# A change to a kernel

A Trainium2 kernel in raw Bass. Each change is traced through the code before it is run; then its result is given, and at the end why.

## The inputs

From the reference program:

~~~python
D_MODEL = 1024
BATCH = 1
SEQ = 128
DEPTH = 1
DEC_BATCH = 1
DEC_SEQ = 1024
PAST_LEN = 128
GRID_W = 64
MLA_HEADS = 8
QK_NOPE = 64
QK_ROPE = 32
V_DIM = 64
Q_LORA = 384
KV_LORA = 256
ROPE_BASE = 10000.0
Q_BLOCK = 128
HG_HEADS = 4
HG_DK = 128
HG_DV = 128
HG_WIDTH = HG_HEADS * HG_DV
HG_CHUNK = 16
D_FF = 2816
CONV_W = 3
EPS = 1e-6
IN_SPLITS = [Q_LORA, KV_LORA, QK_ROPE,
             HG_HEADS * HG_DK,
             HG_HEADS * HG_DK,
             HG_HEADS * HG_DK,
             HG_WIDTH,
             HG_WIDTH,
             D_MODEL,
             D_MODEL]
D_IN = sum(IN_SPLITS)
kernel_name = 'mla_hgrn2_convglu_prefix_diffusion_step'
_drawn_inputs = setup_inputs
def setup_inputs(seed: int = 0) -> dict:
    key = jax.random.key(seed)
    ks = iter(jax.random.split(key, 40))
    def nrm(shape, scale):
        return jax.random.normal(next(ks), shape, jnp.float32) * scale
    def gain(shape):
        return 1.0 + nrm(shape, 0.02)
    D = D_MODEL
    return {
        'x_prompt': nrm((BATCH, SEQ, D), 1.0),
        'x_sample': nrm((DEC_BATCH, DEC_SEQ, D), 1.0),
        'cache_ckv': nrm((DEC_BATCH, DEPTH, PAST_LEN, KV_LORA), 1.0),
        'cache_krope': nrm((DEC_BATCH, DEPTH, PAST_LEN, QK_ROPE), 1.0),
        'state_hgrn_fwd': nrm((DEC_BATCH, DEPTH, HG_HEADS, HG_DK, HG_DV), 0.3),
        'state_hgrn_bwd': nrm((DEC_BATCH, DEPTH, HG_HEADS, HG_DK, HG_DV), 0.3),
        'c': nrm((DEC_BATCH, D), 1.0),
        'c_ctx': nrm((D,), 1.0),
        'w_mod': nrm((DEPTH, D, 6 * D), D ** -0.5),
        'b_mod': nrm((DEPTH, 6 * D), 0.01),
        'g_mix': gain((DEPTH, D)),
        'w_in': nrm((DEPTH, D, D_IN), D ** -0.5),
        'g_q': gain((DEPTH, Q_LORA)),
        'w_uq': nrm((DEPTH, Q_LORA, MLA_HEADS * (QK_NOPE + QK_ROPE)), Q_LORA ** -0.5),
        'g_kv': gain((DEPTH, KV_LORA)),
        'w_ukv': nrm((DEPTH, KV_LORA, MLA_HEADS * (QK_NOPE + V_DIM)), KV_LORA ** -0.5),
        'w_mla_o': nrm((DEPTH, MLA_HEADS * V_DIM, D), (MLA_HEADS * V_DIM) ** -0.5),
        'lb_param': nrm((DEPTH + 1, 2, HG_HEADS * HG_DK), 0.5),
        'g_hg': gain((DEPTH, HG_WIDTH)),
        'w_hg_o': nrm((DEPTH, HG_WIDTH, D), HG_WIDTH ** -0.5),
        'w_out': nrm((DEPTH, D, D), D ** -0.5),
        'g_ffn': gain((DEPTH, D)),
        'w_ffn_in': nrm((DEPTH, D, 2 * D_FF), D ** -0.5),
        'conv_w': nrm((DEPTH, CONV_W, D_FF), CONV_W ** -0.5),
        'conv_b': nrm((DEPTH, D_FF), 0.01),
        'w_ffn_out': nrm((DEPTH, D_FF, D), D_FF ** -0.5),
        'g_final': gain((D,)),
    }
def setup_inputs(seed=0):
    import zlib
    import numpy as np
    out = dict(_drawn_inputs(seed))
    spreads = {}
    factors = {'cache_ckv': 8.0,
     'cache_krope': 8.0,
     'state_hgrn_fwd': 49.656,
     'state_hgrn_bwd': 49.599,
     'b_mod': 3.693,
     'g_mix': 3.286,
     'g_q': 8.0,
     'g_kv': 8.585,
     'g_hg': 8.0,
     'g_ffn': 4.082,
     'conv_b': 36.405,
     'g_final': 7.73}
    for name, (base, spread) in spreads.items():
        noise = np.random.default_rng([zlib.crc32(name.encode()), seed]).standard_normal(out[name].shape)
        drawn = base * np.exp(spread * noise) if base else spread * noise
        out[name] = jnp.asarray(drawn.astype(out[name].dtype))
    for name, factor in factors.items():
        out[name] = (out[name] * factor).astype(out[name].dtype)
    return out
~~~

## The kernel

This version passes the check below. Parts that the changes do not touch are left out, as marked.

~~~python
import numpy as np
import concourse.bass as bass
from concourse import mybir
from contextlib import ExitStack
F32 = mybir.dt.float32
F32R = mybir.dt.float32r
I32 = mybir.dt.int32
ACT = mybir.ActivationFunctionType
ALU = mybir.AluOpType
AX = mybir.AxisListType
P = 128
D = 1024
KD = D // P
TL, TC = 1024, 128
NT = TL + TC
TILES = NT // P
CH, NCH = 384, 3
# ... lines 18 to 37 left out
    at, out = 0, {}
# ... lines 39 to 44 left out
class Arena:
    def __init__(self, nc, offset):
        self.nc, self.at = nc, offset
    def __call__(self, name, shape, dtype=F32):
        size = int(np.prod(shape[1:])) * 4
        t = self.nc.alloc_sbuf_tensor_at(name, list(shape), dtype, offset=self.at)
        self.at += (size + 31) // 32 * 32
        return t
class Signals:
    def __init__(self, nc, ctx, prefix):
        self.nc, self.prefix, self.all = nc, prefix, []
        ctx.callback(self.clear)
    def __call__(self, name):
        self.all.append(self.nc.alloc_semaphore(f"{self.prefix}_{name}"))
        return self.all[-1]
    def clear(self):
        self.nc.clear_and_free_semaphores(self.all)
# ... lines 62 to 64 left out
class WeightStream:
    def __init__(self, nc, arena, sems, tag):
        self.nc = nc
        self.raw = [arena(f"{tag}_w_raw{s}", [P, KD, P]) for s in range(2)]
        self.hi = [arena(f"{tag}_w_hi{s}", [P, KD, P], F32R) for s in range(2)]
        self.lo = [arena(f"{tag}_w_lo{s}", [P, KD, P], F32R) for s in range(2)]
        self.loaded = [sems(f"w_loaded{s}") for s in range(2)]
        self.hi_ready = sems("w_hi_ready")
        self.lo_ready = sems("w_lo_ready")
        self.used = sems("w_used")
    def load(self, sp, c, s, pairs, free=True):
# ... lines 76 to 90 left out
def gemm_chunk(pe, psum, w_hi, w_lo, x_hi, x_lo, kts, before=None):
# ... lines 92 to 103 left out
class Norm:
    def __init__(self, arena, sems, tag, cst, kts, width, rb=None):
        self.cst, self.kts, self.width = cst, kts, width
        self.sq = [arena(f"{tag}_sq{i}", [P, NT]) for i in range(2)]
        self.acc = arena(f"{tag}_acc", [P, NT])
        self.stat = arena(f"{tag}_stat", [P, CH])
        self.rb = arena(f"{tag}_rb", [P, NT]) if rb is None else rb
        self.sq_ready = sems(f"{tag}_sq_ready")
        self.acc_ready = sems(f"{tag}_acc_ready")
        self.sums_ready = sems(f"{tag}_sums_ready")
        self.std_ready = sems(f"{tag}_std_ready")
        self.rstd_ready = sems(f"{tag}_rstd_ready")
        self.rbp_ready = sems(f"{tag}_rbp_ready")
        self.rb_ready = sems(f"{tag}_rb_ready")
# ... lines 118 to 147 left out
    def act_broadcast(self, act, psum3):
        act.wait_ge(self.rbp_ready, 1)
        act.activation(tok3(self.rb[:, :]), psum3[:, 0:NCH, 0:CH], ACT.Copy).then_inc(self.rb_ready, 1)
class Constants:
    def __init__(self, arena):
        self.ident = arena("ident", [P, P])
        self.ones = arena("ones", [P, P])
        self.eps = arena("eps", [P, 8])
        self.cols_a = arena("cols_a", [P, NA])
        self.cols_b = arena("cols_b", [P, NB])
        self.mod = arena("mod", [P, 48, 2])
        self.gain_mix = arena("gain_mix", [P, KD, 2])
        self.gain_ffn = arena("gain_ffn", [P, KD, 2])
        self.lb = arena("lb", [P, 8])
        self.lb1 = arena("lb1", [P, 8])
# ... lines 163 to 172 left out
class LowRank:
    def __init__(self, nc, offset):
        keep = Arena(nc, offset)
        self.q_at = offset
        self.qn_hi, self.qn_lo = keep("qn_hi", [P, 3, NT], F32R), keep("qn_lo", [P, 3, NT], F32R)
        self.c_hi, self.c_lo = keep("ckv_hi", [P, 2, NK], F32R), keep("ckv_lo", [P, 2, NK], F32R)
        self.k_at = keep.at
        self.k_hi = [keep(f"k_hi{e}", [P, NK], F32R) for e in range(2)]
        self.k_lo = [keep(f"k_lo{e}", [P, NK], F32R) for e in range(2)]
        self.rope = keep("rope", [P, NT])
        self.end = keep.at
        self.pqkv = keep("pqkv", [P, 5, NT])
        self.rb_q = Arena(nc, keep.at)("rb_q", [P, NT])
        self.pkr, self.key = keep("pkr", [P, NT]), keep("key", [P, NK])
        self.out_ckv, self.out_kr = keep("out_ckv", [P, KVL]), keep("out_kr", [P, ROPE])
        self.sig_at = keep.at
H_STREAMS = (("f", 1), ("b", 2), ("v", 3), ("q", 0), ("o", 4))
GATE_CHUNKS = 2 * KD
LOW_CHUNKS = (("kv", 0), ("kv", 1), ("kr", 0), ("pq", 0), ("pq", 1), ("pq", 2))
def chunk_order():
    heads = [[(kind, h) for kind, _ in H_STREAMS] for h in range(HH)]
    gates = [("g", n) for n in range(GATE_CHUNKS)]
# ... lines 195 to 198 left out
CHUNKS = chunk_order()
TOTAL = len(CHUNKS)
SLOTS = NCH * TOTAL
# ... lines 202 to 206 left out
def slot_kind(s):
    return CHUNKS[s // NCH][0]
# ... lines 209 to 212 left out
        if slot_kind(s) in ("q", "o", "g"):
# ... lines 214 to 220 left out
SIG_RING = 3
SIG_USE = sigmoid_uses()
# ... lines 223 to 225 left out
        if slot_kind(s) in BY_DVE_KINDS:
# ... lines 227 to 236 left out
    at = {s: [] for s in range(SLOTS)}
# ... lines 238 to 281 left out
def sibling_view(t, first, n, b):
    base = t[:, 0, first:first + n]
    return bass.AP(base.tensor, base.offset, [base.ap[0], [2 * b, n // (2 * b)], [NT + b, 2], [1, b]])
def halves(t, plane, g, b):
    v = t[:, plane, g * CH:(g + 1) * CH].rearrange("p (n h b) -> p n h b", h=2, b=b)
    return v[:, :, 0, :], v[:, :, 1, :]
def block_totals(t, plane, g, b):
    n = CH // (2 * b)
# ... lines 290 to 293 left out
QK = KD // QUARTERS
TAKEN_BY_ACT = (5, 11, 17)
# ... lines 296 to 302 stand in the diff
        first = Arena(nc, base)
        x_rows = [first(f"x_rows{t}", [P, D]) for t in range(TILES)]
        assert first.at <= base + KD * NT * 4
        first = Arena(nc, base + KD * NT * 4)
# ... lines 307 to 310 left out
        assert first.at <= base + 2 * KD * NT * 4
        first = Arena(nc, upper)
# ... lines 313 to 337 left out
        orow = Arena(nc, rows_at)("ostat", [P, CH])
        lbt = early("lbt", [P, 24])
        assert early.at <= low.sig_at - 2 * NT * 4 - KD * 32 * 4
        over = Arena(nc, early_end)
        w_mod = [over(f"s2_w_mod{i}", [P, KD, 512]) for i in range(2)]
        w2_hi = Arena(nc, early_end - NT * 4)("w_chunk2_hi", [P, KD, P], F32R)
        w2_lo = over("w_chunk2_lo", [P, KD, P], F32R)
        assert first_end <= over.at - KD * P * 4 and over.at <= w_mod_end
        k_tok = Arena(nc, early_end)("k_tok", [P, 2, TILES, P])
        osq = kd
        sigt = [Arena(nc, low.sig_at + i * CH * 4)(f"sig{i}", [P, CH]) for i in range(SIG_RING)]
        pqkv, pkr, key, rope = low.pqkv, low.pkr, low.key, low.rope
        norm_kv = Norm(Arena(nc, low.q_at), sems, "nkv", cst, 2, KVL)
        norm_q = Norm(Arena(nc, low.q_at), sems, "nq", cst, 3, QL, low.rb_q)
        small = Arena(nc, low.q_at + 5 * NT * 4)
        ckv_rows, kr_rows = small("ckv_rows", [P, KVL]), small("kr_rows", [P, 96])
        ckv_t = small("ckv_t", [P, 2, PAST])
# ... lines 355 to 361 stand in the diff
        cc_clear, silu_ready, cc_ready, lb_exp, lb_step = sems("cc_clear"), sems("silu_ready"), sems("cc_ready"), sems("lb_exp"), sems("lb_step")
        x_loaded, sq_done, x_std, x_rstd = [sems(f"x_loaded{t}") for t in range(TILES)], sems("x_sq"), sems("x_std"), sems("x_rstd")
        xs_ready, xt_ps = sems("x_scaling_ready"), sems("x_transposed")
# ... lines 365 to 367 left out
        h_y, h_hi_ready, h_lo_ready = sems("h_y"), sems("h_hi_ready"), sems("h_lo_ready")
# ... lines 369 to 422 left out
        with nc.Block() as block:
            @block.sync
            def _(sp):
                def load(c):
                    s = c % 2
                    if CHUNKS[c][0] == "kr":
# ... lines 429 to 436 left out
                                 .rearrange("(k p) n -> p k n", p=P)).then_inc(wm_loaded[n % 2], 16)
                def store_gate(s):
# ... lines 439 to 444 stand in the diff
                def item(kind, h):
                    if kind == "L" and h == 0:
# ... lines 447 to 462 left out
                    if kind == "up_load":
                        sp.wait_ge(q_split_done, 1)
                        sp.wait_ge(ckv_out_t, 1)
                        sp.dma_start(up.raw[:, :, :], io["w_ukv"].rearrange("(k p) n -> p k n", p=P)).then_inc(up_loaded, 16)
# ... lines 467 to 484 left out
                for s in range(SLOTS):
# ... lines 486 to 494 left out
                    if s > 0 and slot_kind(s - 1) == "g":
# ... lines 496 to 505 left out
                    if s == LOW_FIRST + 16:
                        sp.wait_ge(outs, 1)
                        sp.dma_start(io["new_krope"], out_kr[:, :]).then_inc(stored, 16)
# ... lines 509 to 516 stand in the diff
                sp.wait_ge(stored, 32)
            @block.tensor
            def _(pe):
                def product(s, k, n):
                    c, j = divmod(s, NCH)
                    wx, hx = ((0, h_hi), (0, h_lo), (1, h_hi))[n]
                    return pe.matmul(slot_bank(s), weights(c)[wx][:, k, :], hx[:, k, j * CH:(j + 1) * CH],
# ... lines 524 to 528 left out
                def x_tile(t):
                    pe.wait_ge(xs_ready, t + 1)
# ... lines 531 to 564 left out
                def first_chunks(k):
                    if k == 0:
                        x_t_done(pe)
                    pe.wait_ge(h_lo_ready, k + 1)
# ... lines 569 to 606 left out
                def item(kind, h, lv):
# ... lines 608 to 611 left out
                    if kind == "T":
# ... lines 613 to 616 left out
                        pe.wait_ge(by_act, FREED[NCH * CHUNKS.index(("v", h)) + NCH - 1][1])
# ... lines 618 to 623 left out
                    if kind == "L":
                        for g in range(3):
                            n = 3 * lv + g
                            if lv == 0:
                                if g == 0:
                                    pe.wait_ge(kd_ready, h + 1)
                                    pe.wait_ge(f_step, 3 * h + 3)
                                    pe.wait_ge(by_dve, FREED[NCH * CHUNKS.index(("q", h)) + NCH - 1][1])
# ... lines 632 to 767 left out
            def _(act):
# ... lines 769 to 783 left out
                def evict(s):
# ... lines 785 to 799 left out
                    else:
                        u, before, stores = SIG_USE[s]
                        if before is not None:
                            if slot_kind(before) == "g":
                                act.wait_ge(g_stored[u % SIG_RING], 16 * (stores - (kind == "g")))
# ... lines 805 to 946 left out
            def _(pool):
                def item(kind, h, lv):
# ... lines 949 to 953 left out
                    if kind == "K":
# ... lines 955 to 965 left out
                        for g in range(3):
# ... lines 967 to 969 left out
                            lower, _ = halves(kk, 0, g, b)
                            _, of_upper = block_totals(tot[lv - 1], 0, g, b)
                            pool.tensor_tensor(lower, lower, of_upper, ALU.mult)
                            _, upper = halves(kk, 1, g, b)
                            of_lower, _ = block_totals(tot[lv - 1], 1, g, b)
# ... lines 975 to 1011 left out
            def _(dve):
                def evict(s):
# ... lines 1014 to 1016 left out
                    if kind == "q":
                        u, _, _ = SIG_USE[s]
# ... lines 1019 to 1022 left out
                    elif kind == "o":
                        u, _, _ = SIG_USE[s]
# ... lines 1025 to 1040 left out
                def item(kind, h, lv):
# ... lines 1042 to 1062 left out
                    if kind == "L":
# ... lines 1064 to 1068 left out
                        for g in range(3):
# ... lines 1070 to 1080 left out
                            lower, _ = halves(qd, 0, g, b)
                            _, of_upper = block_totals(tot[lv - 1], 1, g, b)
                            dve.tensor_tensor(lower, lower, of_upper, ALU.mult)
                            _, upper = halves(qd, 1, g, b)
                            of_lower, _ = block_totals(tot[lv - 1], 0, g, b)
# ... lines 1086 to 1110 left out
                    if kind == "O":
                        for g in range(3):
                            cols = slice(g * CH, (g + 1) * CH)
                            dve.wait_ge(osq_ready, 3 * h + g + 1)
                            if g == 0:
                                dve.wait_ge(by_dve, FREED[NCH * CHUNKS.index(("o", h)) + NCH - 1][1])
# ... lines 1117 to 1180 left out
                def x_scale(t):
# ... lines 1182 to 1186 left out
                    dve.tensor_scalar(scaling[t % 3][:, :], cst.ident[:, :], rstat[:, 2, t:t + 1], None, ALU.mult).then_inc(xs_ready, 1)
# ... lines 1188 to 1209 left out
                def affine(k):
                    if k >= 2:
                        dve.wait_ge(h_lo_ready, k - 1)
# ... lines 1213 to 1216 left out
                def split_h(k):
                    dve.wait_ge(h_hi_ready, k + 1)
                    dve.tensor_tensor(h_lo[:, k, :], y[k % 2][:, :], h_hi[:, k, :], ALU.subtract).then_inc(h_lo_ready, 1)
# ... lines 1220 to 1291 left out
class HeadTops:
    def __init__(self, sems, low, cst, q_hi, tops, maxima, mx_hi, mx_lo, banks, order):
        self.low, self.cst, self.banks = low, cst, banks
        self.q_hi, self.tops, self.maxima, self.mx_hi, self.mx_lo = q_hi, tops, maxima, mx_hi, mx_lo
        self.order = order
        self.at = {item: n for n, item in enumerate(order)}
        self.full, self.taken = sems("tops_full"), sems("tops_taken")
        self.max_step, self.mx_hi_ready, self.mx_lo_ready = sems("max_step"), sems("mx_hi_ready"), sems("mx_lo_ready")
    def pe(self, pe, h, kind, u):
# ... lines 1301 to 1303 left out
        ps, low, q = self.banks[n % 2], self.low, self.q_hi[h % 2]
# ... lines 1305 to 1348 left out
class UpWeights:
    def __init__(self, nc, offset):
        arena = Arena(nc, offset)
        self.raw = arena("ukv_raw", [P, 2, D])
        self.k_hi, self.k_lo = arena("uk_hi", [P, 2, 512], F32R), arena("uk_lo", [P, 2, 512], F32R)
        self.v_hi, self.v_lo = arena("uv_hi", [P, 2, 512], F32R), arena("uv_lo", [P, 2, 512], F32R)
        self.end = arena.at
# ... lines 1356 to 1365 left out
class MergeHome:
    def __init__(self, nc, below, upper, end):
        kb = KD // 2
        late = Arena(nc, below)
        self.y = [late(f"merge_y{i}", [P, NT]) for i in range(2)]
        self.den = [late(f"o_den{i}", [P, NT]) for i in range(2)]
        self.wo_raw = [late("wo_raw_m0", [P, D])]
        self.den9, self.rden9 = late("den9_last", [P, TILES]), late("rden9_last", [P, TILES])
        assert late.at <= upper
        here = Arena(nc, upper)
        self.rows = [here(f"o_rows{i}", [P, NT]) for i in range(2)]
        self.w_raw = [here(f"s6_w_raw{s}", [P, kb, P]) for s in range(2)]
        self.w_hi = [here(f"s6_w_hi{s}", [P, kb, P], F32R) for s in range(2)]
        self.w_lo = [here(f"s6_w_lo{s}", [P, kb, P], F32R) for s in range(2)]
        self.gates = [here(f"merge_gates{i}", [P, NT]) for i in range(2)]
        self.ready_end = here.at
        mla_hi, mla_lo = here("mla_hi", [P, kb, NT], F32R), here("mla_lo", [P, kb, NT], F32R)
        self.wo_raw.append(here("wo_raw_m1", [P, D]))
        assert here.at <= end
        last = Arena(nc, end)
        self.x_hi = [last("hg_hi", [P, kb, NT], F32R), mla_hi]
        self.x_lo = [last("hg_lo", [P, kb, NT], F32R), mla_lo]
        assert last.at <= HIGH
        top = Arena(nc, HIGH - 32 - kb * 2 * D * 4)
        self.wo_hi = [top(f"wo_hi{k}", [P, D], F32R) for k in range(kb)]
        self.wo_lo = [top(f"wo_lo{k}", [P, D], F32R) for k in range(kb)]
        self.top = HIGH - 32 - kb * 2 * D * 4
def stage_attention(nc, io, cst, sems, psum, lower, more, low, up, home):
    sems.prefix = "s4"
    X_HEAD = 3
    x_loaded, x_hi_ready, x_lo_ready = [sems(f"x_loaded{i}") for i in range(2)], sems("x_hi_ready"), sems("x_lo_ready")
    w_loaded, w_hi_ready, w_lo_ready, g_loaded = sems("w_loaded"), sems("w_hi_ready"), sems("w_lo_ready"), sems("g_loaded")
    assert home.ready_end <= low.k_at
    vst_hi = [more(f"vst_hi{i}", [P, 512], F32R) for i in range(3)]
    vst_lo = [more(f"vst_lo{i}", [P, 512], F32R) for i in range(3)]
    v_uses = [len(range(i, 10, V_RING)) for i in range(V_RING)]
    q_at = lower.at
    q_hi = [lower(f"q_hi{e}", [P, NT], F32R) for e in range(2)]
    q_lo = [lower(f"q_lo{e}", [P, NT], F32R) for e in range(2)]
    qf = lower("qf", [P, NT])
    v_hi, v_lo = [None, None], [None, None]
    v_hi[0], v_lo[0] = lower("v_hi0", [P, 10, P], F32R), lower("v_lo0", [P, 10, P], F32R)
    tops, maxima = lower("att_tops", [P, 8, 3]), lower("att_maxima", [P, TILES])
    mx_hi, mx_lo = lower("mx_hi", [P, P], F32R), lower("mx_lo", [P, P], F32R)
    den9, rden9 = [lower(f"den9_{i}", [P, TILES]) for i in range(2)], [lower(f"rden9_{i}", [P, TILES]) for i in range(2)]
# ... lines 1411 to 1433 left out
    top = HeadTops(sems, low, cst, q_hi, tops, maxima, mx_hi, mx_lo, ps_m, tops_order)
# ... lines 1435 to 1460 left out
    def walk(unit, item):
# ... lines 1462 to 1480 left out
        for h in range(HEADS):
            for kind, u in HEAD_ITEMS:
# ... lines 1483 to 1496 left out
                        item("S", u - 10, h + 1)
                else:
                    item(kind, u, h)
    def sync(sp):
        sp.dma_start(uq_raw[:, :, :], io["w_uq"].rearrange("(k p) n -> p k n", p=P)).then_inc(uq_loaded, 16)
        def unit(kind, x, u):
            n = B_AT[kind, x, u]
            if kind == "k" and u == 2:
                sp.wait_ge(u_dve, n + 1)
                for name, src in (("k_hi", kst_hi), ("k_lo", kst_lo)):
# ... lines 1507 to 1566 left out
        def load_merge(k):
            if k == 0:
                sp.wait_ge(u_full, len(B_UNITS))
            if k < KD // 2:
                if k >= 2:
                    sp.wait_ge(x_lo_ready, k - 1)
                sp.dma_start(home.rows[k % 2][:, :], io["o_hg"][k * P:(k + 1) * P, :]).then_inc(x_loaded[k % 2], 16)
                return
            w = io["w_hg_o"].rearrange("(k p) n -> p k n", p=P)
            for c in range(2):
                sp.dma_start(home.w_raw[c][:, :, :], w[:, :, c * P:(c + 1) * P]).then_inc(w_loaded, 16)
            for c in range(2):
                sp.dma_start(home.gates[c][:, :], io["gates"][(KD + c) * P:(KD + c + 1) * P, :]).then_inc(g_loaded, 16)
        def store(h):
            sp.wait_ge(o_read, 2 * h + 2)
            sp.dma_start(io["o_mla"][h * P:(h + 1) * P, :], o_raw[h % 2][:, :]).then_inc(o_stored[h % 2], 16)
        walk(unit, item)
    def tensor(pe):
# ... lines 1585 to 1608 left out
        def item(kind, u, h):
# ... lines 1610 to 1617 left out
            if kind == "S":
# ... lines 1619 to 1627 left out
                parts = ((low.k_hi, q_hi), (low.k_hi, q_lo), (low.k_lo, q_hi))
# ... lines 1629 to 1638 left out
            if kind == "V":
# ... lines 1640 to 1654 left out
                parts = ((v_hi, p_hi), (v_hi, p_lo), (v_lo, p_hi))
# ... lines 1656 to 1665 left out
    def scalar(act):
# ... lines 1667 to 1709 left out
        def item(kind, u, h):
# ... lines 1711 to 1744 left out
            if kind == "X" and u < KD // 2:
# ... lines 1746 to 1749 left out
                act.activation(home.x_hi[0][:, u, :], home.rows[u % 2][:, :], ACT.Copy).then_inc(x_hi_ready, 1)
            if kind == "X" and u == KD // 2:
                act.wait_ge(w_loaded, 32)
                for c in range(2):
                    act.activation(home.w_hi[c][:, :, :], home.w_raw[c][:, :, :], ACT.Copy).then_inc(w_hi_ready, 1)
# ... lines 1755 to 1861 left out
def stage_merge(nc, io, cst, sems, psum, home, m_hi, m_lo, partial, att):
    sems.prefix = "s6"
    KB = KD // 2
    x_hi, x_lo, w_raw, w_hi, w_lo = home.x_hi, home.x_lo, home.w_raw, home.w_hi, home.w_lo
    rows, den, gates, y = home.rows, home.den, home.gates, home.y
    wo_loaded, wo_hi_ready, wo_lo_ready = [sems(f"wo_loaded{i}") for i in range(2)], sems("wo_hi_ready"), sems("wo_lo_ready")
    psum = [psum[:, 4 * i:4 * i + 4, :] for i in range(2)]
# ... lines 1869 to 1877 left out
    def sync(sp):
# ... lines 1879 to 1885 left out
        def load_gate(c):
# ... lines 1887 to 1889 left out
            sp.dma_start(gates[c % 2][:, :], io["gates"][at:at + P, :]).then_inc(g_loaded[c % 2], 16)
# ... lines 1891 to 1901 left out
        def load_wo(k):
            if k >= 2:
                sp.wait_ge(wo_lo_ready, k - 1)
            sp.dma_start(home.wo_raw[k % 2][:, :], io["w_out"][k * P:(k + 1) * P, :]).then_inc(wo_loaded[k % 2], 16)
# ... lines 1906 to 1911 left out
        at = (HEADS - 1) * P
        sp.dma_start(home.den9[:, :], io["o_mla"][at:at + 1, :].rearrange("o (p n) -> (o p) n", n=TILES)).then_inc(last_loaded, 16)
# ... lines 1914 to 1929 left out
    def scalar(act):
# ... lines 1931 to 1937 left out
        def split_wo(k):
            act.wait_ge(wo_loaded[k % 2], 16 * (k // 2 + 1))
            act.wait_ge(bank_ps, 3 * KD)
            act.activation(home.wo_hi[k][:, :], home.wo_raw[k % 2][:, :], ACT.Copy).then_inc(wo_hi_ready, 1)
# ... lines 1942 to 1991 left out
    def vector(dve):
# ... lines 1993 to 1999 left out
        def split_wo(k):
            dve.wait_ge(wo_hi_ready, k + 1)
            dve.tensor_tensor(home.wo_lo[k][:, :], home.wo_raw[k % 2][:, :], home.wo_hi[k][:, :], ALU.subtract).then_inc(wo_lo_ready, 1)
        def gate_chunk(c):
# ... lines 2004 to 2008 left out
            for j in range(NCH):
# ... lines 2010 to 2012 left out
                dve.tensor_tensor(dst, psum[c % 2][:, j, 0:CH], gates[c % 2][:, cols], ALU.mult).then_inc(gated, 1)
# ... lines 2014 to 2016 left out
        dve.wait_ge(att["gates"], 32)
        dve.wait_ge(last_loaded, 16)
        dve.reciprocal(home.rden9[:, :], home.den9[:, :]).then_inc(last_inverse, 1)
# ... lines 2020 to 2029 left out
PAIRS = DFF // P // 2
GEMMS = 2 * PAIRS
X_RING = 3
# ... lines 2033 to 2038 left out
HT = P // 2
SENT = TILES - 2
PART_TILES = ((0, 5), (5, TILES))
ORDER = (1, 2, 6, 3, 7, 4, 5)
# ... lines 2043 to 2057 left out
    return max(count_of(i, q, b, ORDER) for b in range(2))
# ... lines 2059 to 2061 left out
def stage_out_ffn(nc, io, cst, sems, psum, base, m_hi, m_lo, h_hi, h_lo, home, merge):
    sems.prefix = "s8"
# ... lines 2064 to 2073 left out
    xs_at = first.at
# ... lines 2075 to 2093 left out
    def extra(arena, n, lo):
        (extra_lo if lo else extra_hi)[n] = arena(f"extra_{'lo' if lo else 'hi'}{n}", [P, TILES, KB2, HT], F32R)
    here = Arena(nc, after_h)
# ... lines 2097 to 2102 left out
    slot6_at = here.at
    slot(here, 6)
# ... lines 2105 to 2112 stand in the diff
    slot(here, 7)
    assert here.at <= y_at
    here = Arena(nc, y_at)
    raw1_at = here.at
    raw.append(here("ffn_raw1", [P, 2, KD, P]))
    assert here.at <= gt1_at
# ... lines 2119 to 2121 left out
    assert here.at <= raw0_at
    here = Arena(nc, e_at)
    conv = [here(f"conv{i}", [P, NT]) for i in range(2)]
    s_raw[7] = here("s_raw7", [P, KB2, P])
    here = Arena(nc, home.top)
# ... lines 2127 to 2132 left out
    here = Arena(nc, base)
# ... lines 2134 to 2140 left out
    for i, at in enumerate((raw0_at, raw1_at)):
# ... lines 2142 to 2146 left out
    for i, at in enumerate((slot6_at, slot4_at)):
# ... lines 2148 to 2150 left out
    here = Arena(nc, home.top)
# ... lines 2152 to 2155 left out
    here = Arena(nc, slot1_at + 2 * D * 4)
# ... lines 2157 to 2159 left out
    here = Arena(nc, after_h)
    x1_back = [here(f"x1_back{i}", [P, HALF]) for i in range(4)]
    assert here.at <= slot1_at
    here = Arena(nc, back_at)
    x1_back += [here(f"x1_back{i}", [P, HALF]) for i in range(4, 6)]
    assert here.at <= slot6_at
    here = Arena(nc, x1_at)
    x2 = [here(f"x2_{i}", [P, D]) for i in range(3)]
    assert here.at <= slot7_at
    here = Arena(nc, e_at)
# ... lines 2170 to 2187 left out
    x_loaded, x1_stored = [sems(f"x_loaded{i}") for i in range(X_RING)], [sems(f"x1_stored{i}") for i in range(X_RING)]
    o_ps, o_gated, o_added = sems("out_product"), sems("out_gated"), sems("out_added")
    o_half = sems("out_weights_free")
    sq_done, std_done, rstd_done, xs_ready = sems("sq_done"), sems("std_done"), sems("rstd_done"), sems("xs_ready")
    t_ps, y_ready, h_hi_ready, h_lo_ready = sems("transposed"), sems("y_ready"), sems("h_hi_ready"), sems("h_lo_ready")
# ... lines 2193 to 2195 left out
    x_ready = {(n, b): sems(f"extra_loaded{n}_{b}") for n in range(3) for b in range(2)}
# ... lines 2197 to 2224 left out
    def wait_source(engine, i, q):
        if q in (1, 2, 4):
            engine.wait_ge(raw_loaded[i % 2], 32 * (i // 2 + 1))
        else:
            engine.wait_ge(s_ready, 5 * i + 2 + S_ORDER.index(q))
    def operand(k, q, lo, b):
        a, z = PART_TILES[b]
        if q in (6, 7, 4):
            t = (extra_lo if lo else extra_hi)[(6, 7, 4).index(q)]
            return t[:, a:z, k, :]
        x, half = {1: (0, 0), 2: (1, 0), 3: (1, 1), 5: (0, 1)}[q]
        t = h_lo if lo else h_hi
        return t[:, KB2 * x + k, :].rearrange("p (t h s) -> p t h s", h=2, s=HT)[:, a:z, half, :]
    def sync(sp):
        def load_wo(k):
            n = k - WO_HERE
            if n >= WO_RING:
                sp.wait_ge(wo_lo_ready, n - WO_RING + 1)
# ... lines 2243 to 2253 stand in the diff
            sp.wait_ge(e_lo_ready, t + 1)
            for n, src in enumerate((e_hi, e_lo)):
                sp.dma_start(io["extra"][n * 3 * P:(n + 1) * 3 * P, t * KB2 * HT:(t + 1) * KB2 * HT].rearrange("(o p) n -> p o n", p=P),
                             src[t % 2][:, :, :, :].rearrange("p o k s -> p o (k s)").bitcast(F32)).then_inc(e_stored[t % 2], 16)
        def load_extra(n, b, lo):
# ... lines 2259 to 2261 left out
            sp.dma_start(dst[n][:, a:z, :, :].rearrange("p t k s -> p (t k s)").bitcast(F32),
                         io["extra"][row:row + P, a * KB2 * HT:z * KB2 * HT]).then_inc(x_ready[n, b], 16)
# ... lines 2264 to 2268 left out
        def load_step(j):
            p, k = divmod(j, KO)
            s = raw_slot(j)
            if j < 2:
                sp.wait_ge(w_lo_ready, 7 * (GEMMS - 1 + j))
            elif j < 4:
                sp.wait_ge(product, 14 * GEMMS)
# ... lines 2276 to 2306 left out
        for t in range(TILES - 1):
            sp.wait_ge(o_added, t + 1)
            sp.dma_start(io["x1"][t * P:(t + 1) * P, :], x1[t % X_RING][:, :]).then_inc(x1_stored[t % X_RING], 16)
            if t + X_RING < TILES:
                sp.wait_ge(x1_stored[t % X_RING], 16 * (t // X_RING + 1))
                sp.wait_ge(xs_ready, t + 1)
# ... lines 2313 to 2327 left out
        sp.wait_ge(o_added, t + 1)
        sp.dma_start(io["x1"][t * P:(t + 1) * P, :], x1[t % X_RING][:, :]).then_inc(x1_stored[t % X_RING], 16)
        sp.wait_ge(e_stored[(SENT - 1) % 2], 32 * ((SENT - 1) // 2 + 1))
# ... lines 2331 to 2338 stand in the diff
            if i % 2 == 0 and i >= 2:
                store_u(i // 2 - 1)
# ... lines 2341 to 2360 left out
    def split_weight(act, i, q):
        wait_source(act, i, q)
        if i == 0:
            if q in (1, 2):
                act.wait_ge(wo_lo_ready, KD - WO_HERE)
            elif q == 6:
                act.wait_ge(o_half, 1)
            elif q == 3:
                act.wait_ge(o_ps, O_UNITS)
            elif q == 7:
                act.wait_ge(t_ps, 2 * (TILES - 1))
            else:
                act.wait_ge(o_gated, O_UNITS)
        else:
            act.wait_ge(product, product_count(i - 1, q))
        act.activation(w_hi[q][:, :, :], weight_source(i, q), ACT.Copy).then_inc(w_hi_ready, 1)
    def scalar(act):
# ... lines 2378 to 2385 left out
        def square_rows(t):
            act.wait_ge(o_added, t + 1)
            act.activation(xs[t % 2][:, :], x1[t % X_RING][:, :], ACT.Square, accum_out=stat[:, 0, t:t + 1]).then_inc(sq_done, 1)
        def affine(t):
            g = group(t)
            act.wait_ge(t_ps, 2 * t + 2)
            if t >= 2:
                act.wait_ge(h_lo_ready, t - 1)
# ... lines 2394 to 2398 left out
        def h_split(t):
            act.wait_ge(t_ready, t + 1)
            act.activation(h_hi[:, :, t * P:(t + 1) * P], y[t % 2][:, :, :], ACT.Copy).then_inc(h_hi_ready, 1)
# ... lines 2402 to 2410 left out
        def copy(i, b):
            act.wait_ge(product, count_of(i, 1, b, ORDER))
            if i == 0:
                act.wait_ge(xs_ready, TILES - 1)
                act.wait_ge(x1_stored[0], 16 * TILES // X_RING)
            else:
                act.wait_ge(posted, count_of(i - 1, 6, b, POSTED))
            act.activation(p1[:, part_cols(b)], acc(i, 1, b), ACT.Copy).then_inc(copied, 1)
# ... lines 2419 to 2421 left out
        def split_step(j):
# ... lines 2423 to 2425 left out
            if j == 0:
                act.wait_ge(product, product_count(GEMMS - 1, 1))
            elif j == 1:
                act.wait_ge(product, product_count(GEMMS - 1, 3))
# ... lines 2430 to 2432 left out
            if j == 0:
                act.wait_ge(product, product_count(GEMMS - 1, 6))
            elif j == 1:
                act.wait_ge(product, product_count(GEMMS - 1, 4))
# ... lines 2437 to 2559 left out
    def tensor(pe):
# ... lines 2561 to 2568 left out
        def transposes(t):
            pe.wait_ge(xs_ready, t + 1)
            for half in range(2):
# ... lines 2572 to 2576 left out
                last.then_inc(t_ps, 1)
# ... lines 2578 to 2590 left out
        def strassen(i, q, b):
            pe.wait_ge(w_lo_ready, 7 * i + ORDER.index(q) + 1)
            if i == 0:
                pe.wait_ge(h_lo_ready, 5 if b == 0 else TILES)
                if q in (6, 7, 4):
                    pe.wait_ge(x_ready[(6, 7, 4).index(q), b], 32)
# ... lines 2597 to 2620 left out
        def unit_free(p, o):
            n = 6 * p + o
            if n < 8:
                pe.wait_ge(posted, count_of(GEMMS - 1, LAST_USERS[n // 2], n % 2, POSTED))
# ... lines 2625 to 2680 left out
    def vector(dve):
        def residual(t):
            for half in range(2):
# ... lines 2684 to 2687 left out
                if half == 0 and t >= 2:
                    dve.wait_ge(t_ps, 2 * (t - 2) + 2)
# ... lines 2690 to 2692 left out
            dve.wait_ge(x_loaded[t % X_RING], 16 * (t // X_RING + 1))
            dve.tensor_tensor(x1[t % X_RING][:, :], x1[t % X_RING][:, :], xs[t % 2][:, :], ALU.add).then_inc(o_added, 1)
        def normalize(t):
# ... lines 2696 to 2698 left out
            dve.tensor_scalar(xs[t % 2][:, :], x1[t % X_RING][:, :], stat[:, 2, t:t + 1], None, ALU.mult).then_inc(xs_ready, 1)
        def affine(t):
            g = group(t)
            dve.wait_ge(t_ps, 2 * t + 1)
            if t >= 2:
                dve.wait_ge(h_lo_ready, t - 1)
# ... lines 2705 to 2733 left out
        def h_split(t):
            dve.wait_ge(h_hi_ready, t + 1)
            dve.tensor_tensor(h_lo[:, :, t * P:(t + 1) * P], y[t % 2][:, :, :], h_hi[:, :, t * P:(t + 1) * P],
                              ALU.subtract).then_inc(h_lo_ready, 1)
        def split_weight(i, q):
            dve.wait_ge(w_hi_ready, 7 * i + ORDER.index(q) + 1)
            wait_source(dve, i, q)
            dve.tensor_tensor(w_lo[q][:, :, :], weight_source(i, q), w_hi[q][:, :, :], ALU.subtract).then_inc(w_lo_ready, 1)
        def post(i, q, b):
            dve.wait_ge(product, count_of(i, q, b, ORDER))
# ... lines 2744 to 2753 stand in the diff
                    dve.wait_ge(conv_step, 10 * (i // 2) + 5 * x + 5)
                else:
                    dve.wait_ge(u_ready, i - 1 + x)
            if q in (2, 6):
                dve.wait_ge(copied, count_of(i, 1, b, COPIED))
            if q == 2:
                dve.tensor_tensor(rows_of(0, 0, b), tiled(ps_q), tiled(p1[:, cols]), ALU.add).then_inc(posted, 1)
            if q == 6:
                dve.tensor_tensor(u2[:, cols], ps_q, p1[:, cols], ALU.add).then_inc(posted, 1)
            if q in (3, 7):
                dve.wait_ge(posted, count_of(i, 6, b, POSTED))
                dve.tensor_tensor((u4 if q == 3 else u2)[:, cols], ps_q, u2[:, cols], ALU.add).then_inc(posted, 1)
            if q in (4, 5):
                dve.wait_ge(posted, count_of(i, 7, b, POSTED))
                last = dve.tensor_tensor(rows_of(1, int(q == 5), b), tiled(ps_q), tiled(u2[:, cols]), ALU.add)
                if q == 5:
                    last = dve.tensor_tensor(rows_of(0, 1, b), tiled(ps_q), tiled(u4[:, cols]), ALU.add)
                last.then_inc(posted, 1)
# ... lines 2772 to 2790 left out
        def value(g, x):
# ... lines 2792 to 2794 left out
            dve.tensor_tensor(conv[x][:, :], gpad[x][:, :], conv[x][:, :], ALU.mult).then_inc(u_ready, 1)
        def split_step(j):
            s, r = step_slot(j), raw_slot(j)
            dve.wait_ge(w2_hi_ready, j + 1)
            if j == 0:
                dve.wait_ge(product, product_count(GEMMS - 1, 2))
            elif j == 1:
                dve.wait_ge(product, product_count(GEMMS - 1, 7))
# ... lines 2803 to 2854 left out
        split_weight(0, 6)
        extra_low(TILES - 3)
        last = TILES - 1
        residual(last)
        split_weight(0, 3)
# ... lines 2860 to 2868 stand in the diff
        h_split(last)
        extra_low(last - 1)
        extra_low(last)
        post(0, 3, 0)
        post(0, 7, 0)
        for i in range(GEMMS):
# ... lines 2875 to 2880 left out
            for q, b in events(i):
                if q in POSTED and (i, b) != (0, 0) or (i, b) == (0, 0) and q in (4, 5):
# ... lines 2883 to 2892 stand in the diff
            split_step(j)
            first = (j // KO - 1) * PASS_TILES
# ... lines 2895 to 2897 left out
            if j > KO and j % KO in SQUARE_AT:
                end_add(first + SQUARE_AT.index(j % KO))
            if j > KO and j % KO - 1 in SQUARE_AT:
                end_scale(first + SQUARE_AT.index(j % KO - 1))
# ... lines 2902 to 2904 left out
            if t > TILES - PASS_TILES:
                end_scale(t - 1)
# ... lines 2907 to 2912 stand in the diff
    base = persistent.at
    half = 2 * KD * NT * 4
    upper = base + half + 6 * KD * P * 4
    low = LowRank(nc, upper)
    up = UpWeights(nc, low.end)
# ... lines 2918 to 2924 stand in the diff
    m_hi, m_lo = mix("m_hi", [P, KD, NT], F32R), mix("m_lo", [P, KD, NT], F32R)
    partial = Arena(nc, base + half // 2)("merge_partial", [P, KD, NT])
    again = Arena(nc, base)
# ... lines 2928 to 2933 stand in the diff
        (merge_sync, merge_tensor, merge_scalar, merge_vector, merge_gpsimd), merge_links = stage_merge(nc, io, cst, sems, psum, home, m_hi, m_lo, partial, att_links)
        out_sync, out_tensor, out_scalar, out_vector, out_gpsimd = stage_out_ffn(nc, io, cst, sems, psum, base, m_hi, m_lo, h2_hi, h2_lo, home, merge_links)
# ... lines 2936 to 2941 stand in the diff
            @block.tensor
            def _(pe):
                att_tensor(pe)
# ... lines 2945 to 2947 left out
            def _(act):
                att_scalar(act)
# ... lines 2950 to 2952 left out
            def _(dve):
                att_vector(dve)
# ... lines 2955 to 2957 left out
            def _(pool):
# ... lines 2959 to 3009 left out
    io = {}
    for name, a in arrays.items():
        io[name] = nc.dram_tensor(f"in_{name}", a.shape, mybir.dt.from_np(a.dtype), kind="ExternalInput").ap()
    for name, shape in OUTPUTS:
        flat = (int(np.prod(shape[:-1])), shape[-1])
        io[name] = nc.dram_tensor(f"out_{name}", flat, F32, kind="ExternalOutput").ap()
    for name, rows, cols in (("gates", GATE_CHUNKS * P, NT), ("o_mla", HEADS * P, NT), ("o_hg", HH * DK, NT),
                             ("x1", NT, D), ("rows", 4, D), ("extra", 6 * P, TILES * (KD // 2) * (P // 2)), ("u", DFF, NT), ("q", HEADS * QH, NT), ("mx", 2 * HEADS, NT), ("rden", HEADS, NT)):
        io[name] = nc.dram_tensor(f"scratch_{name}", (rows, cols), F32, kind=SCRATCH).ap()
    for name, rows, cols in (("k_hi", HEADS * VD, NK), ("k_lo", HEADS * VD, NK), ("v_hi", HEADS * P, 10 * VD), ("v_lo", HEADS * P, 10 * VD)):
        io[name] = nc.dram_tensor(f"scratch_{name}", (rows, cols), F32, kind=SCRATCH).ap()
# ... lines 3021 to 3031 left out
~~~

## The check

Each version is built for the chip and then run in the instruction-level simulator with its race detector on. The run must end, and the outputs must be finite and agree with the reference within bounds. A version can fail by a data race, a semaphore race, a deadlock, NaN or inf, wrong values, a read of memory that it has not written, or a refusal by the build. The simulator fills memory that was never written with NaN and refuses most reads of bytes that still belong to an earlier tile. The race detector takes semaphore waits and drains, with what follows from them, as order. Queue order serves between TensorE's matmuls and transposes, except in the row-tile case below; on another engine it does not order a compute instruction's write after an earlier compute instruction's read, whatever the distance. It also counts as data races, when nothing orders them, two engines on one PSUM bank and 32-partition quadrant, reads included; two matmuls from different row tiles of one tiling mode into one bank and quadrant; and two Pool instructions in which different Q7 cores both read or both write the same 16 partitions, the cores being counted from each operand's start partition. A wait on an engine's compute instruction covers its earlier compute instructions. Most reads of SBUF or PSUM bytes last written under another tensor's name are refused, padding included.

## Change 1, to the kernel above

~~~diff
--- before.py
+++ after.py
@@ -296,7 +296,7 @@
 def takes(n):
     act = sum(x <= n for x in TAKEN_BY_ACT)
     return ("act", act) if n in TAKEN_BY_ACT else ("dve", n + 1 - act)
-def stage_project(nc, io, cst, base, upper, h_hi, h_lo, low, up):
+def stage_project(nc, io, cst, base, upper, h_hi, h_lo, low, up, g_stored):
     with ExitStack() as ctx:
         sems = Signals(nc, ctx, "s2")
         w = WeightStream(nc, Arena(nc, base + 2 * KD * NT * 4), sems, "s2")
@@ -355,7 +355,6 @@
         out_ckv, out_kr = low.out_ckv, low.out_kr
         psum = ctx.enter_context(nc.psum_tensor("s2_psum", [P, 8, 512], F32))
         b_ps, by_act, by_dve, sig_done = sems("bank_product"), sems("evicted_act"), sems("evicted_dve"), sems("sigmoid_done")
-        g_stored = [sems(f"gate_stored{i}") for i in range(SIG_RING)]
         rot_ready = sems("rot_ready")
         sel_step, wm_loaded = sems("sel_step"), [sems(f"wm_loaded{i}") for i in range(2)]
         consts_loaded, ones_set, vec_t, vec_cols = sems("consts_loaded"), sems("ones_set"), sems("vec_transposed"), sems("vec_columns")
@@ -439,6 +438,8 @@
                     _, n = CHUNKS[s // NCH]
                     u, _, _ = SIG_USE[s]
                     j = s % NCH
+                    if s == SLOTS - 1:
+                        return
                     sp.wait_ge(sig_done, u + 1)
                     sp.dma_start(io["gates"][n * P:(n + 1) * P, j * CH:(j + 1) * CH],
                                  sigt[u % SIG_RING][:, :]).then_inc(g_stored[u % SIG_RING], 16)
@@ -509,8 +510,6 @@
                         sp.wait_ge(outs, 2)
                         sp.dma_start(io["new_ckv"], out_ckv[:, :]).then_inc(stored, 16)
                 store_gate(SLOTS - 1)
-                for i in range(SIG_RING):
-                    sp.wait_ge(g_stored[i], 16 * sum(slot_kind(s) == "g" and SIG_USE[s][0] % SIG_RING == i for s in SIG_USE))
                 sp.wait_ge(ctx_stored, 32 * HH)
                 sp.wait_ge(o_stored, 16 * HH)
                 sp.wait_ge(rows_out, 64)
@@ -2105,8 +2104,12 @@
     s_raw[5] = here("s_raw5", [P, KB2, P])
     assert here.at <= x1_at
     here = Arena(nc, x1_at)
-    p1, u2, u4 = [here(name, [P, TILES * HT]) for name in ("ffn_p1", "ffn_u2", "ffn_u4")]
-    gpad = [here(f"ffn_rows{i}", [P, NT]) for i in range(2)]
+    p1 = here("ffn_p1", [P, TILES * HT])
+    gpad = [here("ffn_rows0", [P, NT])]
+    u4 = here("ffn_u4", [P, TILES * HT])
+    gpad.append(here("ffn_rows1", [P, NT]))
+    assert here.at >= xs_at
+    u2 = here("ffn_u2", [P, TILES * HT])
     assert here.at <= xs_at + D * 4
     here = Arena(nc, xs_at + D * 4)
     slot7_at = here.at
@@ -2243,11 +2246,11 @@
             sp.dma_start(wo_raw[n % WO_RING][:, :], io["w_out"][k * P:(k + 1) * P, :]).then_inc(wo_loaded[n % WO_RING], 16)
         def load_x(t):
             sp.dma_start(x1[t % X_RING][:, :], io["x"](t)).then_inc(x_loaded[t % X_RING], 16)
-        def load_raw(i):
+        def load_raw(i, parts=(0, 1)):
             g, value = divmod(i, 2)
             if i >= 2:
                 sp.wait_ge(w_lo_ready, 7 * (i - 1))
-            for x in range(2):
+            for x in parts:
                 at = (DFF if value else 0) + (2 * g + x) * P
                 sp.dma_start(raw[i % 2][:, x, :, :], win[:, :, at:at + P]).then_inc(raw_loaded[i % 2], 16)
         def store_e(t):
@@ -2331,8 +2334,10 @@
         for n in range(3):
             for lo in range(2):
                 load_extra(n, 1, lo)
+        sp.wait_ge(h_lo_ready, TILES - 1)
+        load_raw(1, (1,))
         sp.wait_ge(h_lo_ready, TILES)
-        load_raw(1)
+        load_raw(1, (0,))
         for i in range(GEMMS):
             if 2 <= i + 1 < GEMMS:
                 load_raw(i + 1)
@@ -2744,10 +2749,14 @@
             cols = part_cols(b)
             ps_q = acc(i, q, b)
             if i == 0 and b == 0 and q == 2:
+                dve.wait_ge(xs_ready, TILES - 1)
+                for x in (0, 1):
+                    dve.wait_ge(x1_stored[x], 16 * TILES // X_RING)
+            if i == 0 and b == 0 and q == 6:
+                dve.wait_ge(t_ps, 2 * TILES)
+            if i == 0 and b == 0 and q == 3:
                 dve.wait_ge(xs_ready, TILES)
-                for x in (1, 2):
-                    dve.wait_ge(x1_stored[x], 16 * TILES // X_RING)
-                dve.wait_ge(t_ps, 2 * TILES)
+                dve.wait_ge(x1_stored[2], 16 * TILES // X_RING)
             if i > 0 and q in (2, 4):
                 x = int(q == 4)
                 if i % 2:
@@ -2860,9 +2869,9 @@
         normalize(last)
         split_weight(0, 7)
         split_weight(0, 4)
+        post(0, 2, 0)
         affine(last)
         h_split(last - 1)
-        post(0, 2, 0)
         combine_last()
         post(0, 6, 0)
         split_weight(0, 5)
@@ -2883,10 +2892,15 @@
                     post(i, q, b)
                 if b == 1 and i % 2 and q == 1:
                     conv_gate(g, 1)
-                if b == 1 and i + 1 < GEMMS:
+                if b == 1 and 1 < i + 1 < GEMMS:
                     split_weight(i + 1, q)
+                if b == 1 and i == 0 and q in ORDER[2:]:
+                    split_weight(1, ORDER[ORDER.index(q) - 2])
                 if b == 1 and i == GEMMS - 1 and q in (3, 4):
                     split_step((3, 4).index(q))
+            if i == 0:
+                for q in ORDER[-2:]:
+                    split_weight(1, q)
         value(PAIRS - 1, 0)
         value(PAIRS - 1, 1)
         for j in range(2, STEPS):
@@ -2907,6 +2921,20 @@
         end_scale(TILES - 1)
     return sync, tensor, scalar, vector, gpsimd
 LOW, HIGH = 16512, 229376
+class LastGate:
+    def __init__(self, nc, io, sig_at, g_stored):
+        self.io, self.g_stored = io, g_stored
+        self.sig = [Arena(nc, sig_at + i * CH * 4)(f"sig_again{i}", [P, CH]) for i in range(SIG_RING)]
+    def store(self, sp):
+        s = SLOTS - 1
+        _, n = CHUNKS[s // NCH]
+        u, _, _ = SIG_USE[s]
+        j = s % NCH
+        sp.dma_start(self.io["gates"][n * P:(n + 1) * P, j * CH:(j + 1) * CH],
+                     self.sig[u % SIG_RING][:, :]).then_inc(self.g_stored[u % SIG_RING], 16)
+    def wait(self, sp):
+        for i in range(SIG_RING):
+            sp.wait_ge(self.g_stored[i], 16 * sum(slot_kind(s) == "g" and SIG_USE[s][0] % SIG_RING == i for s in SIG_USE))
 def program(nc, io):
     persistent = Arena(nc, LOW)
     cst = Constants(persistent)
@@ -2918,7 +2946,9 @@
     assert low.sig_at + SIG_RING * CH * 4 <= HIGH and up.end <= low.sig_at
     arena = Arena(nc, base)
     h_hi, h_lo = arena("h_hi", [P, KD, NT], F32R), arena("h_lo", [P, KD, NT], F32R)
-    stage_project(nc, io, cst, base, upper, h_hi, h_lo, low, up)
+    g_stored = [nc.alloc_semaphore(f"gate_stored{i}") for i in range(SIG_RING)]
+    stage_project(nc, io, cst, base, upper, h_hi, h_lo, low, up, g_stored)
+    last_gate = LastGate(nc, io, low.sig_at, g_stored)
     lower, more = Arena(nc, base), Arena(nc, up.end)
     home = MergeHome(nc, base + half, upper, low.end)
     mix = Arena(nc, base)
@@ -2928,6 +2958,7 @@
     h2_hi, h2_lo = again("h2_hi", [P, KD, NT], F32R), again("h2_lo", [P, KD, NT], F32R)
     with ExitStack() as ctx:
         sems = Signals(nc, ctx, "s4")
+        sems.all += g_stored
         psum = ctx.enter_context(nc.psum_tensor("late_psum", [P, 8, 512], F32))
         (att_sync, att_tensor, att_scalar, att_vector, att_gpsimd), att_links = stage_attention(nc, io, cst, sems, psum, lower, more, low, up, home)
         assert lower.at <= upper and more.at <= HIGH
@@ -2936,6 +2967,8 @@
         with nc.Block() as block:
             @block.sync
             def _(sp):
+                last_gate.store(sp)
+                last_gate.wait(sp)
                 att_sync(sp)
                 merge_sync(sp)
                 out_sync(sp)
~~~

### Trace

1. The hunks in order.
- `stage_project` takes `g_stored` as an argument, and its own allocation of those three semaphores is removed.
- `store_gate` returns at once for `s == SLOTS - 1`, dropping one `sig_done` wait and one DMA from `sigt` to `io["gates"]`.
- The three closing `g_stored[i]` waits of the first block's SP stream are removed.
- FFN arena at `x1_at`: the order changes from p1, u2, u4, rows0, rows1 to p1, rows0, u4, rows1, u2.
- `load_raw` gains `parts`; `load_raw(1)` is split into part 1 after `h_lo_ready >= 8` and part 0 after `h_lo_ready >= 9`.
- `post` for i = 0, b = 0: new waits for q = 2, 6 and 3.
- `post(0, 2, 0)` moves ahead of `affine(last)`.
- The `split_weight(1, q)` calls on VectorE are delayed by two events.
- New class `LastGate`: tensors `sig_again0..2` at `low.sig_at`, a store and the three waits.
- `program` allocates `g_stored`, adds it to the second `Signals`, and runs `last_gate.store` and `last_gate.wait` first on SP in the second block.

2. The source of the moved store. In `stage_project` the ring is `sigt = [Arena(nc, low.sig_at + i * CH * 4)(f"sig{i}", [P, CH]) ...]`. Each entry is 384 × 4 = 1536 bytes per partition, at `sig_at`, `sig_at + 1536` and `sig_at + 3072`. `LastGate` builds `Arena(nc, sig_at + i * CH * 4)(f"sig_again{i}", [P, CH])`, at the same three addresses with the same shape. `Arena.__call__` passes `name` to `alloc_sbuf_tensor_at`, so these are new tensors named `sig_again0..2` over the bytes of `sig0..2`.

3. Who writes those bytes under the new name? `self.sig` occurs twice in the class: at allocation and as the source in `sp.dma_start(self.io["gates"][...], self.sig[u % SIG_RING][:, :])`. `last_gate` is built after `stage_project` returns and is passed to no stage. Only `store` and `wait` are called on it. No instruction writes `sig_again{i}`. The first block can only write the last gate through `sigt`, that is under `sig{u % 3}`, because the new tensors are out of its reach. The passing store read `sigt[u % SIG_RING]`, the name that was written.

4. The read itself. `last_gate.store(sp)` is the first SP instruction of the second block, before `att_sync(sp)`. With s = SLOTS − 1 and SLOTS = 3 × TOTAL, j = s % 3 = 2, so the DMA fills columns 768 to 1152 of gate chunk n from `sig_again[u % 3]`. The check states that most reads of bytes last written under another tensor's name are refused. All 1536 bytes per partition were last written as `sig{u % 3}`. The read is refused, and no schedule alters this, since it depends on names alone.

5. Could something stop the run earlier, at the end of the first block? The removed waits covered every gate store. ScalarE's ring wait, `act.wait_ge(g_stored[u % SIG_RING], 16 * (stores - (kind == "g")))`, covers only the store that precedes a reuse of a slot. The stores for slots SLOTS − 3 and SLOTS − 2, if both are gates, have no later reuse, so they may be in flight when the block ends. `g_stored` is no longer in the "s2" `Signals.all`, so `clear_and_free_semaphores` at that exit does not touch it. It is cleared with the second block's set, after `last_gate.wait`. The clear is therefore not racing with those increments.

6. The counts in `last_gate.wait`. The sum is the same expression as before and counts every "g" slot per ring position. The first block issues all but one of them, and `last_gate.store` adds 16 to `g_stored[u % 3]` for the last. Each total is reachable, and each wait is for the full total, so only the complete set of increments meets it. The last store goes to position u % 3, whose previous store ScalarE waited on before it rewrote the slot. The two in-flight stores use the other two semaphores.

7. The dropped `sp.wait_ge(sig_done, u + 1)`. The new store has no semaphore wait on the last sigmoid, and its order rests on the boundary between the two blocks. The lines of `Block` that would show a drain or barrier are left out, so a race here is possible but not shown. The same holds for second-block writes by other engines into `more`, which starts at `up.end <= low.sig_at` and may reach the ring while stores are reading it. Only SP waits on `g_stored`. Which engine writes the tiles in `more` is in lines left out.

8. The FFN layout. p1, u2 and u4 are 9 × 64 × 4 = 2304 bytes each, and the rows are 1152 × 4 = 4608 bytes. Offsets from `x1_at`: p1 0–2304, rows0 2304–6912, u4 6912–9216, rows1 9216–13824, u2 13824–16128. The total of 16128 is unchanged. The declarations of `x1` and `xs` are left out. With three `x1` tiles of 4096 bytes and `xs` behind them, `xs_at` is 12288, the first assert gives 13824 ≥ 12288 and the second gives 16128 ≤ 16384. The old second assert met the same total.

9. The new waits against that layout. q = 2 writes `rows_of(0, 0, b)` in rows0, over `x1[0]` and `x1[1]`. Their last tiles are 6 and 7. It waits `xs_ready >= 8` and `x1_stored[0], [1] >= 16 * 9 // 3 = 48`, which is three stores each. q = 6 writes u2, inside `xs[0]`, whose last tile is 8, and waits `t_ps >= 18`. q = 3 writes u4, over `x1[1]` and `x1[2]`, and waits `xs_ready >= 9` and `x1_stored[2] >= 48`. rows1 spans `x1[2]` and `xs[0]` and is first written at q = 4, after waits that VectorE has already passed. Each overlay has its wait.

10. The earlier `post(0, 2, 0)`. It needs `product` for (0, 2, 0), which needs `h_lo_ready >= 5` and `w_lo_ready >= 2`, and `copied`, which needs `xs_ready >= 8` and `x1_stored[0] >= 48`. It stands after `normalize(last)` and no longer needs `t_ps >= 18`. The printed waits form no cycle, and the TensorE and ScalarE call orders are left out.

11. The split load. `raw_loaded[1]` gets 16 + 16, and `wait_source` waits `32 * (1 // 2 + 1) = 32`, so both parts are required. Part 1 is loaded into `ffn_raw1` at `y_at` after `h_lo_ready >= 8`. `h_split(8)` still reads `y[0]`, while `y[1]` is done after tile 7. Part x = 1 is the upper 8 × 128 × 4 = 4096 bytes, which matches `y[1]` if the two are laid in order; that declaration is left out.

12. The delayed splits. For i = 0, b = 1, q = 6, 3, 7, 4, 5 give `split_weight(1, ·)` for 1, 2, 6, 3, 7, and the tail adds 4 and 5. This is `ORDER` in full, seven increments, provided `events(0)` yields those q in that order. For i ≥ 1, `1 < i + 1 < GEMMS` keeps the old calls. The `w_lo_ready` counts agree.

13. Weighing. The read of `sig_again[u % 3]` is certain on every schedule and comes at the first SP instruction of the second block, ahead of all FFN changes. The races in step 7 are possible only and depend on lines left out. The FFN edits close on the printed lines. The run is expected to stop at `last_gate.store` with a refused read of bytes that still belong to `sig{u % 3}`.

Verdict before the run: it reads memory that it has not written, or goes out of bounds (chance of passing: 10 in 100).

### Result

The version read memory that it had not written, or went out of bounds.

~~~text
RuntimeError: Attempt to read data for sbuf tensor sig_again2_8450 (id: 120) accessed memory that's potentially conflicting with
  - sig2_148 (line 50, 
~~~

## Trying a fix

Steps 2 to 4 found it: the message's reader is `sig_again2_8450`, its owner `sig2_148`; then it is cut. The store must use `sigt` itself. Step 7's open race gets a VectorE wait, since `vst_lo[1]` and `vst_lo[2]` overlap ring entries 0 and 1.

~~~diff
--- before.py
+++ after.py
@@ -346,5 +346,5 @@
         k_tok = Arena(nc, early_end)("k_tok", [P, 2, TILES, P])
         osq = kd
-        sigt = [Arena(nc, low.sig_at + i * CH * 4)(f"sig{i}", [P, CH]) for i in range(SIG_RING)]
+        sigt = low.sigt = [Arena(nc, low.sig_at + i * CH * 4)(f"sig{i}", [P, CH]) for i in range(SIG_RING)]
         pqkv, pkr, key, rope = low.pqkv, low.pkr, low.key, low.rope
         norm_kv = Norm(Arena(nc, low.q_at), sems, "nkv", cst, 2, KVL)
@@ -2925,5 +2925,5 @@
     def __init__(self, nc, io, sig_at, g_stored):
         self.io, self.g_stored = io, g_stored
-        self.sig = [Arena(nc, sig_at + i * CH * 4)(f"sig_again{i}", [P, CH]) for i in range(SIG_RING)]
+        self.sig = sig_at
     def store(self, sp):
         s = SLOTS - 1
@@ -2949,5 +2949,5 @@
     g_stored = [nc.alloc_semaphore(f"gate_stored{i}") for i in range(SIG_RING)]
     stage_project(nc, io, cst, base, upper, h_hi, h_lo, low, up, g_stored)
-    last_gate = LastGate(nc, io, low.sig_at, g_stored)
+    last_gate = LastGate(nc, io, low.sigt, g_stored)
     lower, more = Arena(nc, base), Arena(nc, up.end)
     home = MergeHome(nc, base + half, upper, low.end)
@@ -2985,4 +2985,5 @@
             @block.vector
             def _(dve):
+                last_gate.wait(dve)
                 att_vector(dve)
                 merge_vector(dve)
~~~

The store now reads the tensor that the sigmoid wrote, so the name conflict goes. SP issues it without needing VectorE, and the full `g_stored` totals are reachable, so the added wait cannot deadlock. The risks left are the order at the block boundary, a write to the ring's bytes by an engine other than VectorE, and a fault in the FFN overlays or moved waits that the early stop hid. Chance of passing: 74 in 100.

The patched version passed the check.

The pass confirms the shared tensor as the cure of the refused read; the patched version was not run on a chip. `last_gate.wait(dve)` was not tested alone and may be more order than needed: that VectorE writes `vst_lo` is a guess at left-out lines. It gives up the overlap of the gate stores with VectorE's attention work. SP has its own `last_gate.wait(sp)`; the diff gives TensorE, ScalarE and Pool no such wait. Sharing the tensor moves no other bytes than the refused store would have moved, so that part only meets the check's rule on names.

## Why change 1 failed

The deciding rule is the check's own: most reads of bytes last written under another tensor's name are refused. The original kernel met it because `store_gate` read `sigt[u % SIG_RING]`, the written name, for every gate.

Both names have the same offset, shape and dtype, so on a chip the DMA would move the same bytes; only the checker objects to the second name.

The trace in hindsight. Steps 3 and 4 decided it, and they hold.

Step 7's possible races are narrowed but not settled. The printed sizes put `low.sig_at` 9344 bytes past `up.end`, and the tiles `vst_lo[1]` and `vst_lo[2]` at 8192 to 12288, so `more` does reach the ring. The patched version passed with VectorE held behind the gate stores. It also passed without the dropped `sig_done` wait.

The FFN edits of steps 8 to 12 stand unchanged in the patched version, which passed with them.

Resting on left-out lines or a guess: step 6 (`SIG_USE`), step 7 (block boundary, which engine writes the tiles in `more`), steps 8 and 9 (`xs_at` taken as 12288), step 10 (call orders), step 11 (layout of `y`), step 12 (`events(0)`).

To carry over. When a read of an SBUF buffer moves into a later block or a new class, check that it uses the tensor object that was written: most reads of a fresh allocation at the same offset under a new name, with no writer of its own, are refused.
